# A change to a kernel

A Trainium2 kernel in raw Bass. Each change is traced through the code before it is run; then its result is given, and at the end why.

## The inputs

From the reference program:

~~~python
D_MODEL = 1024
BATCH = 1
SEQ = 512
DEPTH = 1
DEC_BATCH = 8
DEC_SEQ = 4
PAST_LEN = 4096
PAGE_SIZE = 128
S5_WIDTH = D_MODEL // 2
S5_GROUP = 16
S5_GROUPS = S5_WIDTH // S5_GROUP
S5_STATE = 64
RET_HEADS = 4
RET_DK = D_MODEL // 8
RET_DV = D_MODEL // 8
RET_WIDTH = RET_HEADS * RET_DV
RET_CHUNK = 128
MIX_WIDTH = S5_WIDTH + RET_WIDTH
IN_WIDTH = S5_WIDTH + RET_HEADS * (2 * RET_DK + 2 * RET_DV)
IN_SPLITS = (S5_WIDTH,
             S5_WIDTH + RET_HEADS * RET_DK,
             S5_WIDTH + 2 * RET_HEADS * RET_DK,
             S5_WIDTH + 2 * RET_HEADS * RET_DK + RET_WIDTH)
D_FF = ((8 * D_MODEL // 3 + 255) // 256) * 256
N_MOD = 9
ROPE_BASE = 10000.0
EPS = 1e-6
kernel_name = 'hymba_s5_retnet_macaron_adaln_step'
~~~

The reference program's inputs, by name, type and shape:

~~~text
x_prompt: float32 [1, 512, 1024]
x_sample: float32 [8, 4, 1024]
state_ssm_re: float32 [1, 8, 32, 64]
state_ssm_im: float32 [1, 8, 32, 64]
state_ret: float32 [1, 8, 4, 128, 128]
c_prompt: float32 [1, 1024]
c_sample: float32 [8, 1024]
w_ada: float32 [1, 1024, 9216]
b_ada: float32 [1, 9216]
norm_ffn1: float32 [1, 1024]
ffn1_w_in: float32 [1, 1024, 5632]
ffn1_w_out: float32 [1, 2816, 1024]
norm_mix: float32 [1, 1024]
w_in_mix: float32 [1, 1024, 2560]
s5_lambda_re: float32 [1, 32, 64]
s5_lambda_im: float32 [1, 32, 64]
s5_log_dt: float32 [1, 32]
s5_b_re: float32 [1, 32, 64, 16]
s5_b_im: float32 [1, 32, 64, 16]
s5_c_re: float32 [1, 32, 16, 64]
s5_c_im: float32 [1, 32, 16, 64]
s5_d: float32 [1, 512]
s5_w_glu: float32 [1, 512, 1024]
w_out_mix: float32 [1, 1024, 1024]
norm_ffn2: float32 [1, 1024]
ffn2_w_in: float32 [1, 1024, 5632]
ffn2_w_out: float32 [1, 2816, 1024]
w_ada_final: float32 [1024, 2048]
b_ada_final: float32 [2048]
norm_final: float32 [1024]
~~~

## The kernel

This version passes the check below. Parts that the changes do not touch are left out, as marked.

~~~python
from contextlib import ExitStack, contextmanager
import numpy as np
import concourse.bass as bass
from concourse import mybir
F32, F32R = mybir.dt.float32, mybir.dt.float32r
ALU, ACT = mybir.AluOpType, mybir.ActivationFunctionType
P = 128
D_MODEL, SEQ, DEC_BATCH, DEC_SEQ, PAST_LEN = 1024, 512, 8, 4, 4096
D_FF = ((8 * D_MODEL // 3 + 255) // 256) * 256
EPS = 1e-6
DT = D_MODEL // P
HALVES = 2
HP, HS = SEQ // 2, DEC_BATCH * DEC_SEQ // 2
HALF = HP + HS
NS = DEC_BATCH * DEC_SEQ
TOK = SEQ + NS
NC_ = 1 + DEC_BATCH
FT = D_FF // P
HT = FT // 2
KMAX = HT
HEADS, DK, DV = 4, P, P
CT, NT, SEG = 4, 16, 128
ADA_BLOCKS, ADA_UNITS, ADA_N = 22, 4, 512
MOD_TILES = ADA_BLOCKS * 4
SH1, SC1, G1, SH2, SC2, G2, SH3, SC3, G3, SHF, SCF = range(0, MOD_TILES, DT)
UP = [(0, HT, DT), (15, HT, DT), (48, HT, DT), (63, HT, DT)]
DOWN = [(11, 4, HT), (26, 4, HT), (59, 4, HT), (74, 4, HT)]
PROJ_U, PROJ_REST, GLU, OUT = (30, 2, DT), (32, 8, DT), (40, 4, 4), (44, 4, DT)
# ... lines 29 to 52 left out
class Steps:
    def __init__(self, eng, sem):
        self.eng, self.sem, self.base, self.k = eng, sem, 0, 0
    def mark(self, ins):
        ins.then_inc(self.sem, 1)
        self.k += 1
    def wait(self):
        self.eng.wait_ge(self.sem, self.base + self.k)
    def step(self, ins):
        self.mark(ins)
        self.wait()
    @contextmanager
    def loop(self, start, end, per):
        before = self.base + self.k
        with self.eng.Fori(start, end) as i:
            self.base, self.k = (i - start) * per + before, 0
            yield i
            assert self.k == per, (self.k, per)
        self.base, self.k = before + (end - start) * per, 0
def build(nc, a):
    with ExitStack() as ctx:
        def sb(name, shape, dt=F32):
            return ctx.enter_context(nc.sbuf_tensor(name, shape, dt))
        sems = {}
        def sem(name):
            if name not in sems:
                sems[name] = ctx.enter_context(nc.semaphore(name))
            return sems[name]
        x = sb("x", [P, DT, HALVES, HALF])
        h_hi = sb("h_hi", [P, DT, HALVES, HALF], F32R)
        h_lo = sb("h_lo", [P, DT, HALVES, HALF], F32R)
# ... lines 84 to 86 left out
        mod = sb("mod", [P, MOD_TILES, NC_])
# ... lines 88 to 93 left out
        hs32 = root[:].rearrange("p h n -> p (h n)")[:, 0:DT * NS].rearrange("p (t h n) -> p t h n", t=DT, h=HALVES)
        gs = [sb(f"gs{s}", [P, HALVES, HS]) for s in range(2)]
        tmp = [sb(f"tmp{s}", [P, HALVES, HALF]) for s in range(2)]
        h32 = [sb(f"h32_{s}", [P, HALVES, HALF]) for s in range(2)]
# ... lines 98 to 114 left out
        proj = sb("proj", [P, 20, TOK])
        bus = sb("bus", [P, 2, NT, NS])
        norm_tmp, norm_out = (proj[:, n:n + DT].rearrange("p t (h c) -> p t h c", h=HALVES) for n in (DT, 0))
# ... lines 118 to 120 left out
        with ExitStack() as late:
            def lsb(name, shape):
                return late.enter_context(nc.sbuf_tensor(name, shape, F32))
# ... lines 124 to 132 left out
        with ExitStack() as life:
            def rsb(name, shape):
                return life.enter_context(nc.sbuf_tensor(name, shape, F32))
            bu = [rsb(f"bu{s}", [P, 2, 4, SEG]) for s in range(2)]
# ... lines 137 to 140 left out
            swap = rsb("swap", [P, TOK])
        with ExitStack() as life:
            def rsb(name, shape):
                return life.enter_context(nc.sbuf_tensor(name, shape, F32))
            ks = rsb("ks", [P, TOK])
            vt, kt = rsb("vt", [P, 5, DV]), rsb("kt", [P, 5, DK])
            sc = rsb("sc", [P, 10 * P])
# ... lines 148 to 156 left out
        rope = [t[:].rearrange("p h n -> p (h n)") for t in (sumsq, root)]
        vs = rope[0]
        acc = [ctx.enter_context(nc.psum_tensor(f"acc{s}", [P, 2, 512], F32)) for s in range(2)]
        pn = ctx.enter_context(nc.psum_tensor("pn", [P, 2, 512], F32))
# ... lines 161 to 168 left out
        def prompt(t):
            return t[:, :, 0:HP]
        def sample(t):
            return t[:, :, HP:HALF]
# ... lines 173 to 184 left out
        raw_in = [sem(f"raw_in{s}") for s in range(2)]
        hi_ready = [sem(f"hi_ready{s}") for s in range(2)]
        lo_ready = [sem(f"lo_ready{s}") for s in range(2)]
        acc_ready = [sem(f"acc_ready{s}") for s in range(2)]
        acc_free = [sem(f"acc_free{s}") for s in range(2)]
        ada_in = [sem(f"ada_in{u}") for u in range(ADA_UNITS)]
        ada_hi_ready, ada_lo_ready, ada_used = sem("ada_hi_ready"), sem("ada_lo_ready"), sem("ada_used")
        ada_row_ready, ada_turned, mod_ready = sem("ada_row_ready"), sem("ada_turned"), sem("mod_ready")
        prm_in, x_in, b_in, c_in = sem("prm_in"), sem("x_in"), sem("b_in"), sem("c_in")
        rope_in, h0_in, hc_in, s0_in, hsm_in = sem("rope_in"), sem("h0_in"), sem("hc_in"), sem("s0_in"), sem("hsm_in")
        silu_c, c_hi_ready, c_ready = sem("silu_c"), sem("c_hi_ready"), sem("c_ready")
        sumsq_ready, ms_ready, root_ready = sem("sumsq_ready"), sem("ms_ready"), sem("root_ready")
        diag_ready, rstd_ready = sem("diag_ready"), sem("rstd_ready")
        tile_ready = [sem("tile_even"), sem("tile_odd")]
        h_hi_ready = [sem("h_hi_even"), sem("h_hi_odd")]
        h_lo_ready = [sem("h_lo_even"), sem("h_lo_odd")]
        hs_ready, hs_hi_ready, hs_lo_ready, scaled = sem("hs_ready"), sem("hs_hi_ready"), sem("hs_lo_ready"), sem("scaled")
        hid_hi_ready, hid_lo_ready = sem("hid_hi_ready"), sem("hid_lo_ready")
        y_even, y_odd = sem("y_even"), sem("y_odd")
        stored = sem("stored")
        act_step, dve_step, pool_step = sem("act_step"), sem("dve_step"), sem("pool_step")
        s5_angle, s5_exp, s5_trig, bbar_ready, bbar_turned, lb_ready = (sem(n) for n in (
            "s5_angle", "s5_exp", "s5_trig", "bbar_ready", "bbar_turned", "lb_ready"))
        staged, b_done, bs_done = sem("staged"), sem("b_done"), sem("bs_done")
        bu_ready, bus_ready, y_used = sem("bu_ready"), sem("bus_ready"), sem("y_used")
        bu_used, xi_ready, y_ready = sem("bu_used"), sem("xi_ready"), sem("y_ready")
        z_ready, xr_ready, x_last_ready, lbs_clear = (sem(n) for n in ("z_ready", "xr_ready", "x_last_ready", "lbs_clear"))
        xs_ready, xs_last_ready, ys_ready, y_all = (sem(n) for n in ("xs_ready", "xs_last_ready", "ys_ready", "y_all"))
        gelu_ready, g_hi_ready, g_lo_ready, m_hi_ready, m_lo_ready = (sem(n) for n in (
            "gelu_ready", "g_hi_ready", "g_lo_ready", "m_hi_ready", "m_lo_ready"))
        lcs_staged, krot_ready, qrot_ready, qsw_ready, ksw_ready = (sem(n) for n in (
            "lcs_staged", "krot_ready", "qrot_ready", "qsw_ready", "ksw_ready"))
        m32_ready, r_lo_ready = sem("m32_ready"), sem("r_lo_ready")
# ... lines 218 to 222 left out
        tk_ready, scores_ready, spp_ready, sp_ready, sn_ready, ot_ready, head_stored = (sem(n) for n in (
            "tk_ready", "scores_ready", "spp_ready", "sp_ready", "sn_ready", "ot_ready", "head_stored"))
        eps_ready, table_done, pool_settled, dve_settled = (sem(n) for n in (
# ... lines 226 to 228 left out
        def _(sp):
# ... lines 230 to 335 left out
            sp.wait_ge(head_stored, 16 * 2 * HEADS + 16)
        @block.gpsimd
        def _(pool):
            st = Steps(pool, pool_step)
            def tt(out, in0, in1, op, moving=False):
                if moving:
                    pool.sem_inc(pool_settled, 1)
                return pool.tensor_tensor(out, in0, in1, op)
            def split_lo(pair, s, k):
                pool.wait_ge(hi_ready[s], pair + 1)
                tt(w_lo[s][:, 0:k], w_raw[s][:, 0:k], w_hi[s][:, 0:k].bitcast(F32), ALU.subtract).then_inc(lo_ready[s], 1)
            def split_pairs(phase, start=0):
                first, n, k = phase
                with pool.Fori(start, n) as i:
# ... lines 350 to 357 stand in the diff
                        .then_inc(h_lo_ready[0], 1)
            def normed_phase(j, phase):
                split_lo(phase[0], 0, phase[2])
# ... lines 361 to 368 left out
            pool.sem_inc(sumsq_ready, 1)
# ... lines 370 to 374 left out
            pool.sem_inc(xi_ready, 2)
            def segment(ct, j):
                gi, b = 4 * ct + j, j % 2
                er, ei = et[:, 0, bass.ds(4 * ct, 4), :], et[:, 1, bass.ds(4 * ct, 4), :]
                pa_, pb_ = view4(h32[0]), view4(h32[1])
                pool.wait_ge(z_ready, gi + 1)
                pool.wait_ge(y_ready, gi + 1)
                pool.wait_ge(xi_ready, gi + 2)
# ... lines 383 to 400 stand in the diff
                pool.wait_ge(xi_ready, 4 * ct + 4 + 2)
# ... lines 402 to 408 stand in the diff
            pool.sem_inc(r_lo_ready, 1)
            st.step(pool.memset(epsm[:, :, 0:1], EPS))
            st.step(pool.memset(epsm[:, :, 1:2], -0.5))
            pool.wait_ge(hsm_in, 16)
            def spread_v(h):
                pool.wait_ge(kt_ready, h + 1)
                if not (isinstance(h, int) and h == 0):
# ... lines 416 to 422 stand in the diff
                if not last:
# ... lines 424 to 439 stand in the diff
            split_pairs(DOWN[2])
            split_pairs(UP[3])
            split_pairs(DOWN[3])
        @block.scalar
        def _(act):
            st = Steps(act, act_step)
            def copy(out, in_, scale=1.0):
                return nc.scalar.activation(out, in_, ACT.Copy, scale=scale)
            def split_hi(pair, s, k, first_use=False):
                act.wait_ge(raw_in[s], 16 * pair + 16)
                if not first_use:
                    act.wait_ge(acc_ready[s], pair)
                copy(w_hi[s][:, 0:k], w_raw[s][:, 0:k]).then_inc(hi_ready[s], 1)
            def ada_split(b, u):
                act.wait_ge(ada_in[u], 16 * b + 16)
                if not (isinstance(b, int) and b == 0 and u < 2):
                    act.wait_ge(ada_used, 4 * b + (u - 1))
                copy(ada_hi[u % 2][:], ada_raw[u][:]).then_inc(ada_hi_ready, 1)
            def ada_read(b):
                act.wait_ge(ada_used, 4 * b + 4)
                if not (isinstance(b, int) and b == 0):
                    act.wait_ge(ada_turned, b)
                copy(ada_row, pa[0:2 * NC_, :]).then_inc(ada_row_ready, 1)
# ... lines 463 to 466 left out
            copy(c_split[:, :, 0:NC_], act_c.rearrange("p (t n) -> p t n", n=NC_)).then_inc(c_hi_ready, 1)
# ... lines 468 to 471 left out
            for u in range(2, 4):
                ada_split(0, u)
            ada_read(0)
            act.wait_ge(s5_angle, 1)
# ... lines 476 to 499 stand in the diff
                    if i == 0:
                        act.wait_ge(hs_ready, j + 1)
                        copy(h_hi[:, :, :, HP:HALF], hs32).then_inc(hs_hi_ready, 1)
                    act.wait_ge(tile_ready[1], done)
                    copy(prompt(h_hi[:, odd]), prompt(norm_out[:, odd])).then_inc(h_hi_ready[1], 1)
            def up(phase, block0, normed=False):
                first = phase[0]
                def hidden(f, ada, first_use=False, k_next=DT, split=False):
# ... lines 508 to 514 left out
                    act.wait_ge(acc_ready[0], pair + 1)
                    if not first_use:
                        act.wait_ge(acc_free[1], pair)
# ... lines 518 to 522 left out
                    act.wait_ge(acc_free[1], pair + 1)
                    copy(hid_hi[:, f], h32[0][:]).then_inc(hid_hi_ready, 1)
# ... lines 525 to 534 left out
            def splits(phase, start=0):
                first, n, k = phase
                with act.Fori(start, n - 1) as i:
                    split_hi(i + first, 1, k)
                    split_hi(i + (first + 1), 0, k)
# ... lines 540 to 548 stand in the diff
            st.step(nc.scalar.activation(lc[:, :, 1, :], lc[:, :, 1, :], ACT.Copy, scale=-1.0))
            splits(DOWN[0])
            act.wait_ge(bbar_turned, 1)
            copy(lb[:], pn[:].rearrange("p r (t n) -> p t r n", t=CT)).then_inc(lb_ready, 1)
# ... lines 553 to 558 left out
            def mixer_order(t):
                return (t[:, 0:SEQ].rearrange("p (h n) -> p h n", h=2), t[:, SEQ:TOK].rearrange("p (h n) -> p h n", h=2))
            def read_proj(pair, s, m, func=ACT.Copy):
                act.wait_ge(acc_ready[s], pair + 1)
                out_p, out_s = mixer_order(proj[:, m])
                nc.scalar.activation(out_p, prompt(acc[s]), func)
                return nc.scalar.activation(out_s, sample(acc[s]), func)
# ... lines 566 to 572 left out
            for i in range(PROJ_U[1]):
# ... lines 574 to 576 left out
                read_proj(pair, 0, 2 * i).then_inc(acc_free[0], 1)
                split_hi(pair + 1, 0, DT)
                read_proj(pair, 1, 2 * i + 1).then_inc(acc_free[1], 1)
            act.sem_inc(bu_ready, 1)
            act.sem_inc(bus_ready, 1)
            act.wait_ge(lbs_clear, 1)
            for s in range(2):
                act.wait_ge(acc_free[s], PROJ_REST[0])
            act.wait_ge(lb_ready, 1)
            def stage(ct):
                for i in range(4):
# ... lines 588 to 601 stand in the diff
                     pt[:, 0:2 * 4 * NS].rearrange("p (r t n) -> p r t n", r=2, t=4)).then_inc(bus_ready, 1)
                read_proj(qa, 0, 4 * ct + 4)
                if not first:
                    act.wait_ge(krot_ready, ct)
# ... lines 606 to 613 stand in the diff
                read_proj(qa, 1, 4 * ct + 5)
                act.wait_ge(qrot_ready, ct + 1)
# ... lines 616 to 630 stand in the diff
            channel_tile(CT - 1, GLU[2], last=True)
            split_hi(GLU[0], 1, GLU[2])
            act.wait_ge(krot_ready, CT)
            act.wait_ge(qrot_ready, CT)
            for s in range(2):
                act.wait_ge(acc_free[s], GLU[0])
            def copy_vk(h):
                if not (isinstance(h, int) and h == 0):
                    act.wait_ge(scores_ready, h)
                copy(vs, proj[:, 4 * h + 6]).then_inc(vs_ready, 1)
                copy(ks[:], proj[:, 4 * h + 5]).then_inc(ks_ready, 1)
# ... lines 642 to 647 stand in the diff
                if vk_next:
# ... lines 649 to 660 stand in the diff
            with act.Fori(0, HEADS - 2) as h:
                head(h)
            head(HEADS - 2, vk_next=False)
            head(HEADS - 1, vt_next=False, vk_next=False)
            def glu_tile(i, k_next):
# ... lines 666 to 676 stand in the diff
                glu_tile(i, GLU[2])
            glu_tile(GLU[1] - 1, OUT[2])
            split_hi(OUT[0], 1, OUT[2])
            with act.Fori(1, OUT[1]) as i:
                split_hi(i + OUT[0], 0, DT)
# ... lines 682 to 686 left out
            up(UP[2], 0, normed=True)
            splits(DOWN[2])
            up(UP[3], 0)
            splits(DOWN[3])
# ... lines 691 to 697 stand in the diff
            st = Steps(dve, dve_step)
            v = nc.vector
            tt = v.tensor_tensor
            def ada_lo_split(b, u):
                dve.wait_ge(ada_hi_ready, 4 * b + (u + 1))
                tt(ada_lo[u % 2][:], ada_raw[u][:], ada_hi[u % 2][:].bitcast(F32), ALU.subtract).then_inc(ada_lo_ready, 1)
            def read_mod(b):
                dve.wait_ge(ada_turned, b + 1)
                tt(mod[:, bass.ds(4 * b, 4), :], pt[:, 0:4 * NC_].rearrange("p (t n) -> p t n", n=NC_),
                   prmv("bias")[:, bass.ds(4 * b, 4)].unsqueeze(2).broadcast_to([P, 4, NC_]), ALU.add).then_inc(mod_ready, 1)
# ... lines 708 to 715 left out
            def norm_rstd(j):
                dve.wait_ge(root_ready, j + 1)
                st.mark(v.reciprocal(rms[:, 0:4], rms[:, 0:4]))
                st.step(v.reciprocal(rms[0:HS, 4:6], rms[0:HS, 4:6]))
                ident = prmv("ident")
                v.scalar_tensor_tensor(out=view4(tmp[0]), in0=rms[:, 0:4].unsqueeze(2).broadcast_to([P, 4, P]), scalar=float(D_MODEL),
                                       in1=ident.unsqueeze(1).broadcast_to([P, 4, P]), op0=ALU.mult, op1=ALU.mult)
                v.scalar_tensor_tensor(out=tmp[1][0:HS, :, 0:HS], in0=rms[0:HS, 4:6].unsqueeze(2).broadcast_to([HS, 2, HS]),
                                       scalar=float(D_MODEL), in1=ident[0:HS, 0:HS].unsqueeze(1).broadcast_to([HS, 2, HS]),
                                       op0=ALU.mult, op1=ALU.mult).then_inc(diag_ready, 1)
                dve.wait_ge(rstd_ready, j + 1)
            def norm_samples(out, sc, sh):
                rs = pn[:, :, HP:HALF].unsqueeze(1).broadcast_to([P, DT, HALVES, HS])
                st.step(tt(out, x[:, :, :, HP:HALF], rs, ALU.mult))
                for n, op in ((sc, ALU.mult), (sh, ALU.add)):
                    for h in range(HALVES):
                        o = out[:, :, h].rearrange("p t (b s) -> p t b s", s=DEC_SEQ)
                        by_seq = mod[:, n:n + DT, 1 + 4 * h:5 + 4 * h].unsqueeze(3).broadcast_to([P, DT, 4, DEC_SEQ])
                        ins = tt(o, o, by_seq, op)
                        if n == sc:
                            st.mark(ins)
# ... lines 737 to 766 stand in the diff
                    pair = f + first
                    b = f + block0
# ... lines 769 to 777 left out
                    dve.wait_ge(acc_free[0], pair + 1)
                    dve.wait_ge(acc_ready[1], pair + 1)
                    if not (isinstance(f, int) and f == 0):
                        dve.wait_ge(hid_lo_ready, f + HT * UP.index(phase))
                    tt(h32[0][:], tmp[0][:], acc[1][:, :, 0:HALF], ALU.mult).then_inc(acc_free[1], 1)
                    dve.wait_ge(acc_free[1], pair + 1)
                    dve.wait_ge(hid_hi_ready, f + (HT * UP.index(phase) + 1))
# ... lines 785 to 819 left out
            tt(c_split[:, :, NC_:2 * NC_], h32[0][:, 0, 0:DT * NC_].rearrange("p (t n) -> p t n", n=NC_),
               c_split[:, :, 0:NC_].bitcast(F32), ALU.subtract).then_inc(c_ready, 1)
# ... lines 822 to 830 left out
            for part in TWO_PI:
                st.step(v.scalar_tensor_tensor(out=s5t[:, 2], in0=s5t[:, 4], scalar=-part, in1=s5t[:, 2],
                                               op0=ALU.mult, op1=ALU.add))
            st.step(v.tensor_scalar(s5t[:, 2], s5t[:, 2], PI_LOW, -PI_LOW, ALU.min, ALU.max))
            st.step(v.tensor_scalar(s5t[:, 5], s5t[:, 2], -1.0, None, ALU.mult))
            st.step(tt(s5t[:, 3], s5t[:, 2], s5t[:, 5], ALU.max))
# ... lines 837 to 848 stand in the diff
            t0, t1, t2, t3 = (s5t[:, n] for n in (4, 5, 6, 7))
            def unit_length(k):
                st.mark(tt(t0, pr[:, k], pr[:, k], ALU.mult))
                st.step(tt(t1, pi[:, k], pi[:, k], ALU.mult))
                st.step(tt(t0, t0, t1, ALU.add))
                st.step(v.tensor_scalar(t0, t0, -0.5, 1.5, ALU.mult, ALU.add))
                st.mark(tt(pr[:, k], pr[:, k], t0, ALU.mult))
                st.step(tt(pi[:, k], pi[:, k], t0, ALU.mult))
            def s5_constants():
# ... lines 858 to 875 left out
                st.step(tt(t0, t0, t1, ALU.add))
                st.step(tt(s5beta[:, 0], t0, t3, ALU.mult))
                st.mark(tt(t0, s5lam[:, 1], lam[:, 0], ALU.mult))
# ... lines 879 to 885 stand in the diff
            def by_tile(t):
                return flat(t)[:, 0:NT * 32].rearrange("p (t c) -> p t c", t=NT)
            br, bi = by_tile(tmp[0]), by_tile(tmp[1])
            beta_r, beta_i = (s5beta[:, n].unsqueeze(2).broadcast_to([P, NT, 32]) for n in range(2))
# ... lines 890 to 894 left out
            tt(by_tile(h32[1]), by_tile(h32[1]), by_tile(sumsq), ALU.add).then_inc(bbar_ready, 1)
# ... lines 896 to 923 left out
            def read_y(ct, j):
                gi = 4 * ct + j
# ... lines 926 to 929 left out
            def segment(ct, j):
                gi, b = 4 * ct + j, j % 2
# ... lines 932 to 949 left out
                dve.wait_ge(z_ready, gi + 1)
                st.mark(tt(u0, z[b][:, 0], er, ALU.mult))
                st.step(tt(u1, z[b][:, 1], ei, ALU.mult))
                dve.wait_ge(y_ready, gi + 1)
                tt(xc[b][:, 0], u0, u1, ALU.subtract).then_inc(xr_ready, 1)
# ... lines 955 to 963 left out
                else:
                    dve.wait_ge(xr_ready, gi + 1)
                    v.tensor_copy(x_last[:, 0, bass.ds(4 * ct, 4)], xc[1][:, 0, :, SEG - 1]).then_inc(x_last_ready, 1)
                if j >= 2:
# ... lines 968 to 987 stand in the diff
            st.step(v.memset(mv[:], 1.0))
            dve.sem_inc(m32_ready, 1)
# ... lines 990 to 995 stand in the diff
                    dve.wait_ge(o_ready, h)
                tt(qm[:], proj[:, 4 * h + 4, SEQ:TOK].unsqueeze(1).broadcast_to([P, DEC_BATCH, NS]),
# ... lines 998 to 1002 left out
                v.tensor_copy(vt[0:NS, 4], pn[0:NS, 1, DK:DK + DV]).then_inc(kt_ready, 1)
                dve.wait_ge(scores_ready, h + 1)
                at = 0
# ... lines 1006 to 1009 left out
                tt(scs[:], acc[1][0:NS, 0, 2 * P:2 * P + NS], hsv(h, "smask")[0:NS], ALU.mult).then_inc(scm_ready, 1)
# ... lines 1011 to 1068 left out
            dve.sem_inc(y_all, 1)
# ... lines 1070 to 1073 left out
            head_normed(HEADS - 1)
            gated(HEADS - 1)
            def glu_tile(i, first=False):
# ... lines 1077 to 1086 stand in the diff
            with dve.Fori(1, GLU[1]) as i:
                glu_tile(i)
            residuals(OUT, G2, True)
            norm(2, SC3, SH3)
            up(UP[2], 0)
            residuals(DOWN[2], G3, False)
            up(UP[3], 0)
# ... lines 1094 to 1102 stand in the diff
            def unit_of(pair, s, tiles, rhs, first_use=False, ready=None):
                pe.wait_ge(hi_ready[s], pair + 1)
                if not first_use:
                    pe.wait_ge(acc_free[s], pair)
# ... lines 1107 to 1116 left out
                ins.then_inc(acc_ready[s], 1)
# ... lines 1118 to 1132 left out
            def unit(pair, s, k, r_hi, r_lo, first_use=False, ready=None):
                unit_of(pair, s, range(k), lambda t: (r_hi[:, t], r_lo[:, t]), first_use, ready)
# ... lines 1135 to 1151 left out
            def normed(j):
                def ready(t):
# ... lines 1154 to 1157 left out
            def counted(sem_, base):
                return lambda t: pe.wait_ge(sem_, base + t + 1)
            def mean_square(j):
                pe.wait_ge(sumsq_ready, j + 1)
                for h in range(HALVES):
                    for c in range(3):
                        cols = slice(P * c, min(P * (c + 1), HALF))
                        rows, at = (P, 2 * h + c) if c < 2 else (HS, 4 + h)
                        ins = mm(pn[0:rows, 0, HALF + at:HALF + at + 1], sumsq[:, h, cols], prmv("mean")[:, 0:1],
                                 start=True, stop=True)
                ins.then_inc(ms_ready, 1)
                pe.wait_ge(diag_ready, j + 1)
                for h in range(HALVES):
                    mm(pn[:, h, 0:HP], prmv("mean"), view4(tmp[0])[:, 2 * h:2 * h + 2], start=True, stop=True)
                    ins = mm(pn[:, h, HP:HALF], prmv("mean")[0:HS], tmp[1][0:HS, h, 0:HS], start=True, stop=True)
                ins.then_inc(rstd_ready, 1)
            def up(phase, block0, j=None):
# ... lines 1175 to 1192 left out
                ready = None if j is None else normed(j)
# ... lines 1194 to 1203 left out
            def down(phase):
# ... lines 1205 to 1207 left out
                with pe.Fori(1, n) as i:
                    unit(i + first, 0, k, hid_hi, hid_lo)
                    unit(i + first, 1, k, hid_hi, hid_lo)
            pe.wait_ge(prm_in, 16)
            pe.wait_ge(c_ready, 1)
# ... lines 1213 to 1226 stand in the diff
            for r in range(2):
                for t in range(CT):
                    ins = nc.tensor.transpose(pn[:, r, P * t:P * (t + 1)], flat(h32[r])[:, P * t:P * (t + 1)], prmv("ident"))
# ... lines 1230 to 1236 left out
            pe.sem_inc(y_ready, 2)
            def b_u(ct, j):
                pe.wait_ge(bu_ready, 4 * ct + (j + 1))
                for r in range(2):
                    for t in range(4):
                        ins = mm(pn[:, r, SEG * t:SEG * (t + 1)], lbs[:, r, t], proj[:, ct, SEG * j:SEG * (j + 1)],
                                 start=True, stop=True)
                ins.then_inc(b_done, 1)
# ... lines 1245 to 1253 left out
            def channel_tile(ct, first=False, last=False):
                qa = 2 * ct + PROJ_REST[0]
                pe.wait_ge(bus_ready, ct + 1)
                for r in range(2):
# ... lines 1258 to 1278 stand in the diff
            pe.wait_ge(staged, 1)
            b_u(0, 0)
            channel_tile(0, first=True)
            with pe.Fori(1, CT - 1) as ct:
# ... lines 1283 to 1293 left out
            for s in range(2):
                pe.wait_ge(acc_free[s], GLU[0])
# ... lines 1296 to 1315 left out
            def middle(h):
# ... lines 1317 to 1327 left out
                for qt in range(4):
                    for t in range(qt + 1):
                        at = sum(SEQ - P * n for n in range(t)) + P * (qt - t)
# ... lines 1331 to 1337 left out
            def back(h, last=False):
# ... lines 1339 to 1343 left out
                nc.tensor.transpose(pn[:, 1, 2 * P:2 * P + NS], on[0:NS, 4], ident[0:NS, 0:NS]).then_inc(ot_ready, 1)
# ... lines 1345 to 1349 left out
            pe.wait_ge(y_all, 1)
            with pe.Fori(1, HEADS - 1) as h:
                middle(h)
# ... lines 1353 to 1360 stand in the diff
                unit(i + GLU[0], 1, GLU[2], h_hi, h_lo)
            def mixed(t):
                return (h_hi[:, t], h_lo[:, t]) if t >= CT else (glu_hi[:, t], glu_lo[:, t])
            def mixed_ready(t):
                if t >= CT:
                    pe.wait_ge(r_lo_ready, t - CT + 2)
# ... lines 1367 to 1412 left out
def kernel(**inputs):
# ... lines 1414 to 1416 left out
    one = {n: t[0] if t.shape[0] == 1 and n not in ("x_prompt", "c_prompt") else t for n, t in v.items()}
    def tiled(w, k, m, order):
        return np.ascontiguousarray(w.reshape(k + m).transpose(order))
    feeds = {}
# ... lines 1421 to 1424 left out
    for n in (1, 2):
        w = one[f"ffn{n}_w_in"]
        feeds[f"ffn{n}_up"] = tiled(w, (DT, P), (2, FT, P), (3, 2, 1, 0, 4)).reshape(FT, 2, P, DT * P)
        w = one[f"ffn{n}_w_out"]
        feeds[f"ffn{n}_down"] = np.ascontiguousarray(
# ... lines 1430 to 1436 stand in the diff
    prm = np.zeros((P, PRM_N), np.float32)
    def put(name, t):
        prm[:, slice(*PRM[name])] = t.reshape(P, -1)
# ... lines 1440 to 1482 left out
~~~

## The check

Each version is built for the chip and then run in the instruction-level simulator with its race detector on. The run must end, and the outputs must be finite and agree with the reference within bounds. A version can fail by a data race, a semaphore race, a deadlock, NaN or inf, wrong values, a read of memory that it has not written, or a refusal by the build. The simulator fills memory that was never written with NaN and refuses most reads of bytes that still belong to an earlier tile.

## Change 1, to the kernel above

~~~diff
--- before.py
+++ after.py
@@ -350,8 +350,6 @@
                     split_lo(i + first, 0, k)
                     split_lo(i + first, 1, k)
             def norm_lo(j):
-                pool.wait_ge(hs_hi_ready, j + 1)
-                tt(h_lo[:, :, :, HP:HALF], hs32, h_hi[:, :, :, HP:HALF].bitcast(F32), ALU.subtract).then_inc(hs_lo_ready, 1)
                 for i in range(DT // 2):
                     pool.wait_ge(h_hi_ready[0], DT // 2 * j + i + 1)
                     tt(prompt(h_lo[:, 2 * i]), prompt(norm_out[:, 2 * i]), prompt(h_hi[:, 2 * i]).bitcast(F32), ALU.subtract)\
@@ -383,18 +381,21 @@
                 st.mark(tt(pa_, z[b][:, 0], ei, ALU.mult, moving=True))
                 st.step(tt(pb_, z[b][:, 1], er, ALU.mult))
                 tt(xc[b][:, 1], pa_, pb_, ALU.add).then_inc(xi_ready, 1)
+            def rotate(m, swapped, ct, rotated):
+                pool.wait_ge(swapped, ct + 1)
+                tile = proj[:, m]
+                st.mark(tt(tile, tile, rope[0], ALU.mult, moving=True))
+                st.step(tt(swap[:], swap[:], rope[1], ALU.mult))
+                tt(tile, tile, swap[:], ALU.add, moving=True).then_inc(rotated, 1)
             def channel_tile(ct, k_next):
                 qa = 2 * ct + PROJ_REST[0]
                 split_lo(qa, 1, DT)
                 segment(ct, 0)
                 split_lo(qa + 1, 0, DT)
-                pool.wait_ge(qsw_ready, ct + 1)
-                q_tile = proj[:, 4 * ct + 4]
-                st.mark(tt(q_tile, q_tile, rope[0], ALU.mult, moving=True))
-                st.step(tt(swap[:], swap[:], rope[1], ALU.mult))
-                tt(q_tile, q_tile, swap[:], ALU.add, moving=True).then_inc(qrot_ready, 1)
+                rotate(4 * ct + 4, qsw_ready, ct, qrot_ready)
                 segment(ct, 1)
                 split_lo(qa + 1, 1, DT)
+                rotate(4 * ct + 5, ksw_ready, ct, krot_ready)
                 segment(ct, 2)
                 split_lo(qa + 2, 0, k_next)
                 segment(ct, 3)
@@ -402,7 +403,7 @@
                 pool.tensor_copy(x_last[:, 1, bass.ds(4 * ct, 4)], xc[1][:, 1, :, SEG - 1]).then_inc(x_last_ready, 1)
             split_lo(PROJ_REST[0], 0, DT)
             pool.wait_ge(rope_in, 32)
-            with st.loop(0, CT - 1, 10) as ct:
+            with st.loop(0, CT - 1, 12) as ct:
                 channel_tile(ct, DT)
             channel_tile(CT - 1, GLU[2])
             split_lo(GLU[0], 1, GLU[2])
@@ -416,7 +417,7 @@
                     pool.wait_ge(snp_ready, h)
                 tt(vm[0:NS], vt[0:NS, 4, :].unsqueeze(1).broadcast_to([NS, DEC_BATCH, DV]),
                    hsv(h, "bmask")[0:NS].unsqueeze(2).broadcast_to([NS, DEC_BATCH, DV]), ALU.mult, moving=True).then_inc(vm_ready, 1)
-            def head(h, last=False):
+            def head(h, split_g=False, last=False):
                 pool.wait_ge(mv_ready, h + 1)
                 st.step(tt(hrstd[:], mv[:, :, 1:2], epsm[:, :, 0:1], ALU.add))
                 tt(hrstd[:], hrstd[:], epsm[:, :, 1:2], ALU.pow).then_inc(hrstd_ready, 1)
@@ -424,16 +425,19 @@
                     spread_v(h + 1)
                 pool.wait_ge(r_hi_ready, h + 1)
                 tt(h_lo[:, h + 4], tmp[1][:], h_hi[:, h + 4].bitcast(F32), ALU.subtract, moving=True).then_inc(r_lo_ready, 1)
-                pool.wait_ge(g_hi_ready, h + 1)
-                for n, part in ((HP, prompt), (HS, sample)):
-                    at = 0 if part is prompt else SEQ
-                    ins = tt(part(h_lo[:, h]), proj[:, h, at:at + 2 * n].rearrange("p (h n) -> p h n", h=2),
-                             part(h_hi[:, h]).bitcast(F32), ALU.subtract, moving=True)
-                ins.then_inc(g_lo_ready, 1)
+                if split_g:
+                    for m in (2 * h, 2 * h + 1):
+                        pool.wait_ge(g_hi_ready, m + 1)
+                        for n, part in ((HP, prompt), (HS, sample)):
+                            at = 0 if part is prompt else SEQ
+                            ins = tt(part(h_lo[:, m]), proj[:, m, at:at + 2 * n].rearrange("p (h n) -> p h n", h=2),
+                                     part(h_hi[:, m]).bitcast(F32), ALU.subtract, moving=True)
+                        ins.then_inc(g_lo_ready, 1)
             spread_v(0)
-            with st.loop(0, HEADS - 1, 1) as h:
-                head(h)
-            head(HEADS - 1, last=True)
+            with st.loop(0, HEADS // 2, 1) as h:
+                head(h, split_g=True)
+            for h in range(HEADS // 2, HEADS):
+                head(h, last=(h == HEADS - 1))
             split_pairs(GLU, 1)
             split_pairs(OUT)
             normed_phase(2, UP[2])
@@ -476,24 +480,30 @@
             nc.scalar.activation(s5r[:], s5t[:, 1], ACT.Exp)
             nc.scalar.activation(s5pow[:, 1, 0], s5t[:, 2], ACT.Sin)
             nc.scalar.activation(s5pow[:, 0, 0], s5t[:, 3], ACT.Sin).then_inc(s5_trig, 1)
-            with act.Fori(1, 4) as b:
-                for u in range(4):
-                    ada_split(b, u)
-                ada_read(b)
-            split_hi(UP[0][0], 0, DT, first_use=True)
             def norm_root(j):
                 if j == 0:
                     nc.scalar.activation(hrstd[:, 0], eps_t[:], ACT.Sqrt)
                 act.wait_ge(ms_ready, j + 1)
                 nc.scalar.activation(rms[:, 0:4], pn[:, 0, HALF:HALF + 4], ACT.Sqrt, bias=eps_t[:])
                 nc.scalar.activation(rms[0:HS, 4:6], pn[0:HS, 0, HALF + 4:HALF + 6], ACT.Sqrt, bias=eps_t[0:HS]).then_inc(root_ready, 1)
+            def ada_block(b):
+                for u in range(4):
+                    ada_split(b, u)
+                ada_read(b)
+            with act.Fori(1, 3) as b:
+                ada_block(b)
+            act.wait_ge(eps_ready, 1)
+            norm_root(0)
+            ada_block(3)
+            split_hi(UP[0][0], 0, DT, first_use=True)
+            split_hi(UP[0][0], 1, DT, first_use=True)
             def odd_tile(m, out, in_):
                 return nc.scalar.activation(prompt(out), prompt(in_), ACT.Identity, bias=mod[:, m[1], 0:1], scale=mod[:, m[0], 0:1])
             def norm_hi(j, sc, sh):
                 for i in range(DT // 2):
                     done = DT // 2 * j + i + 1
                     even, odd = 2 * i, 2 * i + 1
-                    act.wait_ge(scaled, done)
+                    act.wait_ge(scaled, 5 * j + i + 2)
                     odd_tile((odd + sc, odd + sh), norm_out[:, odd], norm_tmp[:, odd]).then_inc(tile_ready[1], 1)
                     act.wait_ge(tile_ready[0], done)
                     copy(prompt(h_hi[:, even]), prompt(norm_out[:, even])).then_inc(h_hi_ready[0], 1)
@@ -540,9 +550,6 @@
                 split_hi(first + n - 1, 1, k)
                 if first + n < PAIRS:
                     split_hi(first + n, 0, k_tiles(first + n))
-            split_hi(UP[0][0], 1, DT, first_use=True)
-            act.wait_ge(eps_ready, 1)
-            norm_root(0)
             norm_hi(0, SC1, SH1)
             up(UP[0], 4, normed=True)
             act.wait_ge(c_in, 16)
@@ -588,14 +595,14 @@
                     r = slice(32 * i, 32 * i + 32)
                     ins = copy(lbs[r, :, i, :], lb[r, ct])
                 ins.then_inc(staged, 1)
+            def read_bu(ct, j):
+                gi = 4 * ct + j
+                act.wait_ge(b_done, gi + 1)
+                act.wait_ge(bu_used, gi + 1)
+                copy(bu[j % 2][:], pn[:].rearrange("p r (t n) -> p r t n", t=4)).then_inc(bu_ready, 1)
             def channel_tile(ct, k_next, first=False, last=False):
                 qa = 2 * ct + PROJ_REST[0]
-                def read_bu(j):
-                    gi = 4 * ct + j
-                    act.wait_ge(b_done, gi + 1)
-                    act.wait_ge(bu_used, gi + 1)
-                    copy(bu[j % 2][:], pn[:].rearrange("p r (t n) -> p r t n", t=4)).then_inc(bu_ready, 1)
-                read_bu(0)
+                read_bu(ct, 1)
                 split_hi(qa, 1, DT)
                 act.wait_ge(bs_done, ct + 1)
                 copy(bus[:, :, bass.ds(4 * ct, 4), :],
@@ -606,8 +613,8 @@
                 read_swapped(0).then_inc(qsw_ready, 1)
                 act.wait_ge(qsw_ready, ct + 1)
                 act.sem_inc(acc_free[0], 1)
+                read_bu(ct, 2)
                 split_hi(qa + 1, 0, DT)
-                read_bu(1)
                 if not first:
                     act.wait_ge(y_ready, 4 * ct + 2)
                 copy(lcs[:], lc[:, bass.ds(4 * ct, 4)]).then_inc(lcs_staged, 1)
@@ -616,15 +623,17 @@
                 read_swapped(1).then_inc(ksw_ready, 1)
                 act.wait_ge(ksw_ready, ct + 1)
                 act.sem_inc(acc_free[1], 1)
-                split_hi(qa + 1, 1, DT)
-                read_bu(2)
-                read_proj(qa + 1, 0, 4 * ct + 6).then_inc(acc_free[0], 1)
-                split_hi(qa + 2, 0, k_next)
-                read_bu(3)
+                read_bu(ct, 3)
                 if not last:
                     stage(ct + 1)
+                split_hi(qa + 1, 1, DT)
+                read_proj(qa + 1, 0, 4 * ct + 6).then_inc(acc_free[0], 1)
+                if not last:
+                    read_bu(ct + 1, 0)
+                split_hi(qa + 2, 0, k_next)
                 read_proj(qa + 1, 1, 4 * ct + 7, ACT.Silu).then_inc(acc_free[1], 1)
             stage(0)
+            read_bu(0, 0)
             channel_tile(0, DT, first=True)
             with act.Fori(1, CT - 1) as ct:
                 channel_tile(ct, DT)
@@ -642,6 +651,12 @@
             def read_vt(h):
                 act.wait_ge(tv_ready, h + 1)
                 copy(vt[:, 0:4], acc[1][:, 1].rearrange("p (t n) -> p t n", t=4)).then_inc(vt_ready, 1)
+            def gelu(m):
+                nc.scalar.activation(proj[:, m], proj[:, m], ACT.Gelu_apprx_tanh).then_inc(gelu_ready, 1)
+                act.wait_ge(gelu_ready, m + 1)
+                in_p, in_s = mixer_order(proj[:, m])
+                copy(prompt(h_hi[:, m]), in_p)
+                copy(sample(h_hi[:, m]), in_s).then_inc(g_hi_ready, 1)
             def head(h, vt_next=True, vk_next=True):
                 if vt_next:
                     read_vt(h + 1)
@@ -649,12 +664,10 @@
                     copy_vk(h + 2)
                 act.wait_ge(m32_ready, h + 2)
                 copy(h_hi[:, h + 4], tmp[1][:]).then_inc(r_hi_ready, 1)
-                act.wait_ge(y_all, 1)
-                nc.scalar.activation(proj[:, h], proj[:, h], ACT.Gelu_apprx_tanh).then_inc(gelu_ready, 1)
-                act.wait_ge(gelu_ready, h + 1)
-                in_p, in_s = mixer_order(proj[:, h])
-                copy(prompt(h_hi[:, h]), in_p)
-                copy(sample(h_hi[:, h]), in_s).then_inc(g_hi_ready, 1)
+                if vk_next:
+                    act.wait_ge(y_all, 1)
+                    gelu(2 * h)
+                    gelu(2 * h + 1)
             copy_vk(0)
             read_vt(0)
             copy_vk(1)
@@ -666,11 +679,11 @@
                 pair = i + GLU[0]
                 if not (isinstance(i, int) and i == 0):
                     split_hi(pair, 1, GLU[2])
-                act.wait_ge(acc_ready[1], pair + 1)
-                act.wait_ge(acc_free[0], pair)
-                nc.scalar.activation(tmp[0][:], acc[1][:, :, 0:HALF], ACT.Sigmoid).then_inc(acc_free[1], 1)
+                act.wait_ge(acc_ready[0], pair + 1)
+                act.wait_ge(acc_free[1], pair)
+                nc.scalar.activation(tmp[0][:], acc[0][:, :, 0:HALF], ACT.Sigmoid).then_inc(acc_free[0], 1)
                 split_hi(pair + 1, 0, k_next)
-                act.wait_ge(acc_free[0], pair + 1)
+                act.wait_ge(acc_free[1], pair + 1)
                 copy(glu_hi[:, i], h32[0][:]).then_inc(m_hi_ready, 1)
             glu_tile(0, GLU[2])
             with act.Fori(1, GLU[1] - 1) as i:
@@ -691,7 +704,7 @@
             norm_root(3)
             for i in range(DT // 2):
                 odd = 2 * i + 1
-                act.wait_ge(scaled, DT // 2 * 3 + i + 1)
+                act.wait_ge(scaled, 5 * 3 + i + 2)
                 odd_tile((odd + SCF, odd + SHF), x[:, odd], norm_tmp[:, odd]).then_inc(y_odd, 1)
         @block.vector
         def _(dve):
@@ -737,30 +750,35 @@
                     if n == sc:
                         st.wait()
                 return ins
-            def scaled_tiles(i):
-                tt(norm_tmp[:, 2 * i:2 * i + 2, :, 0:HP], x[:, 2 * i:2 * i + 2, :, 0:HP],
-                   pn[:, :, 0:HP].unsqueeze(1).broadcast_to([P, 2, HALVES, HP]), ALU.mult).then_inc(scaled, 1)
-            def even_tile(j, i, out, sc, sh):
-                dve.wait_ge(scaled, DT // 2 * j + i + 1)
-                m = 2 * i
+            steps = ((0,), (1,), (2, 3), (4, 5), (6, 7))
+            def scaled_tiles(tiles):
+                lo, n = tiles[0], len(tiles)
+                tt(norm_tmp[:, lo:lo + n, :, 0:HP], x[:, lo:lo + n, :, 0:HP],
+                   pn[:, :, 0:HP].unsqueeze(1).broadcast_to([P, n, HALVES, HP]), ALU.mult).then_inc(scaled, 1)
+            def even_tile(j, m, out, sc, sh):
+                dve.wait_ge(scaled, 5 * j + (1, 3, 4, 5)[m // 2])
                 return v.tensor_scalar(prompt(out), prompt(norm_tmp[:, m]), mod[:, m + sc, 0:1], mod[:, m + sh, 0:1], ALU.mult, ALU.add)
-            def norm(j, sc, sh):
-                norm_rstd(j)
-                def odd_lo(i):
-                    m = 2 * i + 1
-                    dve.wait_ge(h_hi_ready[1], DT // 2 * j + i + 1)
+            def norm(j, sc, sh, scaled_before=False):
+                if not scaled_before:
+                    norm_rstd(j)
+                def odd_lo(m):
+                    dve.wait_ge(h_hi_ready[1], DT // 2 * j + m // 2 + 1)
                     tt(prompt(h_lo[:, m]), prompt(norm_out[:, m]), prompt(h_hi[:, m]).bitcast(F32), ALU.subtract)\
                         .then_inc(h_lo_ready[1], 1)
-                for i in range(DT // 2):
-                    scaled_tiles(i)
-                    even_tile(j, i, norm_out[:, 2 * i], sc, sh).then_inc(tile_ready[0], 1)
-                    if i == 0:
-                        if j:
-                            dve.wait_ge(hs_lo_ready, j)
-                        norm_samples(hs32, sc, sh).then_inc(hs_ready, 1)
+                for tiles in steps:
+                    if not scaled_before:
+                        scaled_tiles(tiles)
+                    m = tiles[0]
+                    if m % 2 == 0:
+                        even_tile(j, m, norm_out[:, m], sc, sh).then_inc(tile_ready[0], 1)
+                        if m:
+                            odd_lo(m - 1)
+                        else:
+                            norm_samples(hs32, sc, sh).then_inc(hs_ready, 1)
                     else:
-                        odd_lo(i - 1)
-                odd_lo(DT // 2 - 1)
+                        dve.wait_ge(hs_hi_ready, j + 1)
+                        tt(h_lo[:, :, :, HP:HALF], hs32, h_hi[:, :, :, HP:HALF].bitcast(F32), ALU.subtract).then_inc(hs_lo_ready, 1)
+                odd_lo(DT - 1)
             def up(phase, block0, before_last=None):
                 first = phase[0]
                 def hidden(f, ada, turned=None):
@@ -837,12 +855,18 @@
             v.tensor_scalar(s5t[:, 3], s5t[:, 3], -1.0, float(np.pi / 2), ALU.mult, ALU.add).then_inc(s5_angle, 1)
             ada_lo_split(0, 2)
             ada_lo_split(0, 3)
-            with dve.Fori(1, 4) as b:
+            def ada_block(b):
                 ada_lo_split(b, 0)
                 ada_lo_split(b, 1)
                 read_mod(b - 1)
                 ada_lo_split(b, 2)
                 ada_lo_split(b, 3)
+            with dve.Fori(1, 3) as b:
+                ada_block(b)
+            norm_rstd(0)
+            for tiles in steps:
+                scaled_tiles(tiles)
+            ada_block(3)
             read_mod(3)
             scale_mod(0, SC1, 4)
             pr, pi = s5pow[:, 0], s5pow[:, 1]
@@ -879,7 +903,7 @@
                 st.step(tt(t1, t2, lam[:, 1], ALU.mult))
                 st.step(tt(t0, t0, t1, ALU.subtract))
                 st.step(tt(s5beta[:, 1], t0, t3, ALU.mult))
-            norm(0, SC1, SH1)
+            norm(0, SC1, SH1, scaled_before=True)
             up(UP[0], 4, before_last=s5_constants)
             halve_gate(G1, 13)
             dve.wait_ge(b_in, 32)
@@ -968,20 +992,11 @@
                     read_y(ct, j - 2)
                 elif not (isinstance(ct, int) and ct == 0):
                     read_y(ct - 1, j + 2)
-            def rotate_k(ct):
-                dve.wait_ge(ksw_ready, ct + 1)
-                k_tile = proj[:, 4 * ct + 5]
-                st.mark(tt(k_tile, k_tile, rope[0], ALU.mult))
-                st.step(tt(swap[:], swap[:], rope[1], ALU.mult))
-                tt(k_tile, k_tile, swap[:], ALU.add).then_inc(krot_ready, 1)
             def channel_tile(ct):
                 for j in range(4):
                     segment(ct, j)
-                    if j == 2:
-                        rotate_k(ct)
-            dve.wait_ge(rope_in, 32)
             channel_tile(0)
-            with st.loop(1, CT, 4 * 7 + 3 * 6 + 2) as ct:
+            with st.loop(1, CT, 4 * 7 + 3 * 6) as ct:
                 channel_tile(ct)
             read_y(CT - 1, 2)
             read_y(CT - 1, 3)
@@ -990,6 +1005,7 @@
             dve.sem_inc(head_stored, 16)
             dve.wait_ge(hsm_in, 16)
             dve.wait_ge(qrot_ready, CT)
+            dve.wait_ge(krot_ready, CT)
             def operands(h):
                 dve.wait_ge(hc_in, 16 * h + 16)
                 if not (isinstance(h, int) and h == 0):
@@ -1077,10 +1093,10 @@
                 pair = i + GLU[0]
                 if not first:
                     dve.wait_ge(m_lo_ready, i)
+                dve.wait_ge(acc_free[0], pair + 1)
+                dve.wait_ge(acc_ready[1], pair + 1)
+                tt(h32[0][:], tmp[0][:], acc[1][:, :, 0:HALF], ALU.mult).then_inc(acc_free[1], 1)
                 dve.wait_ge(acc_free[1], pair + 1)
-                dve.wait_ge(acc_ready[0], pair + 1)
-                tt(h32[0][:], tmp[0][:], acc[0][:, :, 0:HALF], ALU.mult).then_inc(acc_free[0], 1)
-                dve.wait_ge(acc_free[0], pair + 1)
                 dve.wait_ge(m_hi_ready, i + 1)
                 tt(glu_lo[:, i], h32[0][:], glu_hi[:, i].bitcast(F32), ALU.subtract).then_inc(m_lo_ready, 1)
             glu_tile(0, first=True)
@@ -1094,9 +1110,11 @@
             residuals(DOWN[3], G3, True)
             norm_rstd(3)
             st.step(norm_samples(x[:, :, :, HP:HALF], SCF, SHF))
-            for i in range(DT // 2):
-                scaled_tiles(i)
-                even_tile(3, i, x[:, 2 * i], SCF, SHF).then_inc(y_even, 1)
+            for tiles in steps:
+                scaled_tiles(tiles)
+                m = tiles[0]
+                if m % 2 == 0:
+                    even_tile(3, m, x[:, m], SCF, SHF).then_inc(y_even, 1)
         @block.tensor
         def _(pe):
             mm = nc.tensor.matmul
@@ -1213,14 +1231,17 @@
             pe.wait_ge(c_hi_ready, 1)
             for u in range(4):
                 ada_unit(0, u)
-            with pe.Fori(1, 4) as b:
+            def ada_block(b):
                 ada_unit(b, 0)
                 ada_unit(b, 1)
                 ada_turn(b - 1)
                 ada_unit(b, 2)
                 ada_unit(b, 3)
+            with pe.Fori(1, 3) as b:
+                ada_block(b)
+            mean_square(0)
+            ada_block(3)
             ada_turn(3)
-            mean_square(0)
             up(UP[0], 4, j=0)
             down(DOWN[0])
             pe.wait_ge(bbar_ready, 1)
@@ -1258,21 +1279,21 @@
                     for t in range(4):
                         ins = mm(pt[:, (4 * r + t) * NS:(4 * r + t + 1) * NS], lbs[:, r, t], proj[:, ct, SEQ:TOK], start=True, stop=True)
                 ins.then_inc(bs_done, 1)
+                b_u(ct, 1)
                 unit(qa, 0, DT, h_hi, h_lo)
-                b_u(ct, 1)
                 if not first:
                     c_x(ct - 1, 3)
+                b_u(ct, 2)
                 unit(qa, 1, DT, h_hi, h_lo)
-                b_u(ct, 2)
                 pe.wait_ge(lcs_staged, ct + 1)
                 c_x(ct, 0)
+                b_u(ct, 3)
                 unit(qa + 1, 0, DT, h_hi, h_lo)
-                b_u(ct, 3)
                 c_x(ct, 1)
-                unit(qa + 1, 1, DT, h_hi, h_lo)
                 if not last:
                     pe.wait_ge(staged, ct + 2)
                     b_u(ct + 1, 0)
+                unit(qa + 1, 1, DT, h_hi, h_lo)
                 c_x(ct, 2)
                 if last:
                     c_x(ct, 3)
@@ -1353,8 +1374,9 @@
                 front(h + 1)
                 back(h)
             middle(HEADS - 1)
+            pe.wait_ge(sn_ready, HEADS)
+            unit(GLU[0], 0, GLU[2], h_hi, h_lo, ready=counted(g_lo_ready, 0))
             back(HEADS - 1, last=True)
-            unit(GLU[0], 0, GLU[2], h_hi, h_lo, ready=counted(g_lo_ready, 0))
             unit(GLU[0], 1, GLU[2], h_hi, h_lo)
             with pe.Fori(1, GLU[1]) as i:
                 unit(i + GLU[0], 0, GLU[2], h_hi, h_lo)
@@ -1430,7 +1452,7 @@
             w.reshape(2, HT, P, DT, P).transpose(0, 3, 2, 1, 4)).reshape(2 * 4, 2, P, HT * P)
     order = list(range(CT)) + [CT + HEADS * part + h for h in range(HEADS) for part in range(4)]
     feeds["w_in"] = tiled(one["w_in_mix"], (DT, P), (20, P), (2, 1, 0, 3))[order].reshape(10, 2, P, DT * P)
-    feeds["w_glu"] = tiled(one["s5_w_glu"], (4, P), (2, 4, P), (3, 2, 1, 0, 4)).reshape(4, 2, P, 4 * P)
+    feeds["w_glu"] = tiled(one["s5_w_glu"], (4, P), (2, 4, P), (3, 2, 1, 0, 4))[:, ::-1].reshape(4, 2, P, 4 * P)
     feeds["w_out"] = tiled(one["w_out_mix"], (DT, P), (DT, P), (2, 1, 0, 3)).reshape(4, 2, P, DT * P)
     wa = np.concatenate([one["w_ada"], v["w_ada_final"]], 1)
     feeds["ada"] = tiled(wa, (4, 2, P), (ADA_BLOCKS, ADA_N), (3, 0, 2, 1, 4)).reshape(ADA_BLOCKS, 4, P, 2 * ADA_N)
~~~

### Trace

1. Hunks in order.
 - Pool `norm_lo`: drops the sample subtraction into `h_lo`, which carried `hs_lo_ready`.
 - Pool `rotate`: serves q and k through `proj`, `swap`, `rope`; loop count 10 to 12.
 - Pool `head`: low halves of gelu tiles now two per head, heads 0 and 1.
 - ACT start: `norm_root(0)` moves between ada blocks 2 and 3, both first `split_hi` after it; `scaled` targets change.
 - ACT mixer: `read_bu`, `stage`, `split_hi` reordered.
 - ACT `gelu(2h)`, `gelu(2h+1)`; `glu_tile` swaps `acc[0]` and `acc[1]`.
 - DVE norm: five `steps`, sample low half, `scaled_before`.
 - DVE ada loop is split; `rotate_k` removed; `krot_ready` wait added; GLU swapped; final norm uses five steps.
 - PE: `mean_square(0)` earlier, `b_u` earlier, first GLU unit before the last `back`.
 - Host: `w_glu` gets `[:, ::-1]`.

2. `scaled` counts. Steps are (0), (1), (2,3), (4,5), (6,7), so norm j adds 5. ACT's tiles 1, 3, 5, 7 need 2, 3, 4, 5, and `5 * j + i + 2` gives these. Even tiles 0, 2, 4, 6 need 1, 3, 4, 5, and `(1, 3, 4, 5)[m // 2]` gives these. Norm 3 starts from 15; `5 * 3 + i + 2` is 17 for tile 1, the second step. Its in-place write of `x[:, 1]` follows the scaled read of x. `y_even` still receives four increments.

3. Norm deadlock? DVE at step (1,) issues `scaled_tiles` first, then waits `hs_hi_ready >= j + 1`. ACT needs `scaled` 2, `tile_ready[0]` 1 and `hs_ready`, all issued before that wait, and then increments `hs_hi_ready`. `odd_lo(1)`, (3), (5), (7) wait 1 to 4 of `h_hi_ready[1]` beyond the base, matching ACT's order. `hs_lo_ready` moves to DVE, once per norm for j = 0, 1, 2, as before. The next `norm_samples` write of `hs32` is on DVE itself, and the `rstd_ready` and `scaled` waits lie between. Closed.

4. Early norm 0. PE has finished 12 ada units (blocks 0 to 2) before `mean_square(0)`. ACT's `ada_read(2)` needs `ada_used` 12 and `ada_turned` 2; PE's block 2 contains `ada_turn(1)`, giving 2. ACT then needs `ms_ready`, PE needs `diag_ready`, DVE needs `root_ready`, then `rstd_ready`: a chain without a cycle. ACT's `ada_split(3, 0)` needs `ada_used` 11, already there. DVE's `ada_block(3)` starts after five scaled steps, none of which needs ACT.

5. Does anything overwrite the early norm's data? `pn` keeps rstd until `norm_samples`. Block 3 reads `pa[0:2 * NC_, :]` and `pt[:, 0:4 * NC_]`, not `pn`. `norm_tmp` is `proj` tiles 8 to 15; mod tiles are written into `mod`. `norm_rstd` writes `tmp[0]` and `tmp[1]` before `ada_turn(2)` has read `ada_row`; where `ada_row` lies is left out. Likewise the producer of `eps_ready` and the lines before the first `sumsq_ready` increment are left out, so whether they stand behind a wait on `hi_ready` cannot be read. These remain a residue, not a finding.

6. Step counts. A Pool tile has four segments with one mark and one step each, 8, plus two rotations of 2: 12. DVE loses one mark and one step: `4 * 7 + 3 * 6`. Both agree with the assertion in `loop`.

7. `swap` reuse. ACT's q swap waits `krot_ready >= ct` when not first; Pool's k rotation of ct-1 supplies it. The k swap waits `qrot_ready >= ct + 1`. Inside `rotate`, the mark and step are both waited before the sum reads `tile` and `swap`. Pool has `rope_in >= 32` before the loop; DVE no longer reads rope in these rotations. DVE later waits both rotations at CT. Each Pool operand is SBUF.

8. Mixer order, ct = 0. ACT: stage(0), bu 0, bu 1, split(32, s1), swap q, bu 2, split(33, s0), swap k, bu 3, stage(1), split(33, s1), read 33/0, bu 4, split(34, s0), read 33/1. PE: b_u 0, sample products, b_u 1, unit 32/0, b_u 2, unit 32/1, c_x 0, b_u 3, unit 33/0, c_x 1, b_u 4, unit 33/1, c_x 2. `bu_ready` starts at 1, so b_u j+1 waits for the read of j, protecting `pn`. ACT's bu 2 wants `bu_used` 3, and bu 3 wants 4; the initial count is in an omitted line, but with the two buffers and the target `gi + 1` it is consistent with 2, hence segments 0 and 1 consumed.

9. Cycle through Pool? Segment 0 follows split_lo(32, s1), whose high half precedes bu 2 on ACT. c_x 0, needed before b_u 3, needs Pool segment 0 and `lcs_staged`, both earlier than bu 3. q rotation follows split_lo(33, s0), whose high half is before ACT's `qrot_ready` wait. split_lo(33, s1) is after segment 1; its high half follows bu 3, which needs DVE's consumption of segment 1, and that needs no Pool segment. k rotation needs the swap already issued. bu 4 needs DVE to consume segment 2, needing Pool's segment 0, and b_u 4 behind c_x 1, needing Pool's segment 1, which does not wait for bu 4. No cycle.

10. Middle trip, ct = 1. bu 5 needs b_u 5, after the sample products with `bus_ready` 2. c_x(0, 3) precedes b_u 6; Pool's segment 3 follows split_lo(34, s0), issued by ACT in trip 0. ACT's `lcs` copy wants `y_ready` 6, which is the initial 2 plus c_x 0 to 3. Last trip: `last` omits stage and the next b_u on both engines; PE does c_x 2 and 3. `stage(ct + 1)` follows `b_done` 4ct+4, so every read of old `lbs` is complete; the sample reads precede it in PE order.

11. Gelu. `vk_next` is true for h = 0 and 1, giving m = 0 to 3, and `gelu_ready` targets m + 1 reach 4. Pool waits `g_hi_ready` at the same m in heads 0 and 1 and gives `g_lo_ready` 4. The y results are protected by `y_all`. Pool's loop has one step per head; the other two are unrolled, last without `spread_v`. `r_lo_ready` still rises once per head.

12. GLU swap. The host reverses the axis of length 2, so the gate enters `acc[0]`. ACT waits `acc_ready[0]` and frees slot 0; DVE waits both that free and `acc_ready[1]`, multiplies, and frees slot 1. ACT's next sigmoid waits `acc_free[1] >= pair`, protecting `tmp[0]`. DVE takes one PSUM input.

13. Early GLU unit. PE waits `sn_ready >= HEADS`, then `g_lo_ready` 1 to 4. Score tiles occupy `acc[0]` and part of `acc[1]`; whether `back` touches `acc[0]`, and what precedes `sn_ready`, is left out. ACT could write `tmp[0]` while earlier DVE work uses it? ACT's `head(3)` waits `m32_ready` 5, four heads plus the initial increment, before `glu_tile(0)`, so that closes. Gelu low halves do not depend on the last `back`, so the unit adds no visible cycle.

14. Weighing: printed counts, slots and cross-engine waits close. The riskiest new access is the early rstd in `pn` held across ada block 3, closed by that block's use of `pa` and `pt`. Unseen residue is the place of `ada_row`, the producers of `eps_ready`, and the guard by `sn_ready`. The forecast is a pass.

Verdict before the run: it passes the check (chance of passing: 77 in 100).

### Result

The version failed with a data race.

~~~text
RaceCondition: Single-core race (core 0)
WRITE(mod) without proper synchronization with prior op READ(mod) which is Activation instruction #32, but this WRITE is only synchronized with Activation instructions through #29.
Prior Instruction I-1219 : ACT Activation wait:S[scaled]>=2 out=[dt.float32@proj_set+544:[[10880, 128], [272, 2], [1, 256]]] in=[dt.float32@proj_set+4896:[[10880, 128], [272, 2], [1, 256]], dt.float32@mod_set+9:[[792, 128], [1, 1]], dt.float32@mod_set+81:[[792, 128], [1, 1]], 0] func=ActivationFunctionType.Identity  update:S[tile_odd]++1
Current Instruction I-2428 : DVE TensorScalarPtr wait:S[mod_ready]>=4 out=[dt.float32@mod_set+72:[[792, 128], [1, 72]]] in=[dt.float32@mod_set+72:[[792, 128], [1, 72]], 1, dt.float32@prm_set+353:[[509, 128], [1, 8], [0, 9]]] op0=AluOpType.add reverse0=False op1=AluOpType.mult reverse1=False apply_transpose=False is_tensor_scalar_addr=False is_scalar_tensor_tensor=True is_tensor_tensor_scan=False negate_second_output=False  update:S[dve_step]++1
~~~

## Trying a fix

The current WRITE, I-2428, is DVE's `scale_mod(0, SC1, 4)`: it waits `mod_ready` 4 and rewrites 72 values from `mod_set+72`, tiles 8 to 15. The prior READ, I-1219, is ACT's first `odd_tile`: `mod_set+9` is tile 1, `mod_set+81` tile 9, its wait `scaled` 2. The change issued all five `scaled_tiles` before `ada_block(3)`, `read_mod(3)` and `scale_mod`, so `scaled` 2 no longer implies a finished scale; ACT may read it early. ACT must wait for something later than the scale. `tile_ready[0]` at `done` is that: the even tile follows it on DVE, and ACT waits for it already, one line too late. The moved `norm_rstd(0)` also took its `st.step` from between the scale and the first `even_tile`; unless left-out `scale_mod` waits itself, that read is likely open too, so `st.wait()` follows it.

~~~diff
--- before.py
+++ after.py
@@ -504,7 +504,7 @@
                     done = DT // 2 * j + i + 1
                     even, odd = 2 * i, 2 * i + 1
+                    act.wait_ge(tile_ready[0], done)
                     act.wait_ge(scaled, 5 * j + i + 2)
                     odd_tile((odd + sc, odd + sh), norm_out[:, odd], norm_tmp[:, odd]).then_inc(tile_ready[1], 1)
-                    act.wait_ge(tile_ready[0], done)
                     copy(prompt(h_hi[:, even]), prompt(norm_out[:, even])).then_inc(h_hi_ready[0], 1)
                     if i == 0:
@@ -870,4 +870,5 @@
             read_mod(3)
             scale_mod(0, SC1, 4)
+            st.wait()
             pr, pi = s5pow[:, 0], s5pow[:, 1]
             t0, t1, t2, t3 = (s5t[:, n] for n in (4, 5, 6, 7))
~~~

ACT now reads `mod` only after an even tile that DVE issues behind the waited scale. No count changes. DVE gives each even tile before it waits for the preceding odd tile's `h_hi_ready[1]`, and the first before `hs_hi_ready`, so the earlier ACT wait closes no cycle. `st.wait()` asks only for increments already issued. The reordered mixer and the early GLU unit stand behind this fault and may hide another; that is the main risk. Chance of passing: 74 in 100.

The patched version passed the check.

The pass confirms the two edits together; the patched version was not run on a chip. The moved wait orders tile 1 behind the scale. It adds more than needed: in norms 0 to 2, tiles 3, 5 and 7 give up overlap with their pair's even tile. `st.wait()` rests on left-out `scale_mod` and no run tested it alone. The moved wait does not reach the final `SCF` loop, which waits only on `scaled`.

## Why change 1 failed

Engines are ordered by semaphores alone; the rule is from the Trainium skill's architecture page. Before the change `scaled_tiles` followed `scale_mod` in DVE's program, with the waits of `norm_rstd` between, so `scaled` also meant "scale ready". Later odd tiles had already waited on `tile_ready[0]`. The same fault could give wrong values on a chip (not run): ACT could use the scale without its added 1 and its factor from `prm`.

The trace in hindsight. Steps 2 and 4 are true in what they count but stopped short, and the claim of step 14 that the printed "cross-engine waits close" is false. Step 2 proved the `scaled` targets 2, 3, 4, 5 and stopped at the counts. Step 4 noted that "DVE's `ada_block(3)` starts after five scaled steps, none of which needs ACT", but never asked what else `scaled` had guarded. It was assumed that a right count meant every operand was ready.

The printed `odd_tile` takes `bias=mod[:, m[1], 0:1], scale=mod[:, m[0], 0:1]`. In the failing version's `norm_hi` it comes before `act.wait_ge(tile_ready[0], done)`; the patched version turns that order round.

Step 5 asked what overwrites `pn` and `proj` and whether the `tmp` writes could reach `ada_row`; it mentioned that mod tiles are written into `mod` and did not list that buffer's readers. Step 14 then named `pn` as the riskiest access. The counts in steps 6 and 10 and the GLU swap in step 12 agree with the printed lines.

To carry over. When an increment is moved earlier on its engine, list every write and read that used to precede it there and now follows it, here among others the writes of `read_mod(2)` inside `ada_block(3)`, `read_mod(3)` and `scale_mod`, and check that each consumer of that semaphore that touches those bytes in conflict with them is ordered by another wait.
